# Weight-slab split lead during the start-up and value phase, and the value projection's waits on the normalised input

A Trainium2 kernel in raw Bass, reviewed for correctness before it was run.

## The reference

~~~python
import jax, jax.numpy as jnp
from jax import lax
import numpy as np
D_MODEL = 1024
BATCH = 1
SEQ = 512
DEPTH = 1
MEM_LEN = 256
EPS = 1e-6
NSA_HEADS = 8
NSA_KV_GROUPS = 2
NSA_HEAD_DIM = 128
CMP_BLOCK = 32
CMP_STRIDE = 16
CMP_HIDDEN = 256
SEL_BLOCK = 64
N_SELECT = 16
WINDOW = 512
Q_BLOCK = 128
ROPE_THETA = 500000.0
ROT_DIM = NSA_HEAD_DIM // 4
RET_HEADS = 4
RET_QK_DIM = 64
RET_V_DIM = 128
RET_CHUNK = 128
RET_THETA = 10000.0
MEM_HEADS = 4
MEM_HEAD_DIM = 128
NSA_WIDTH = NSA_HEADS * NSA_HEAD_DIM
RET_WIDTH = RET_HEADS * RET_V_DIM
MEM_WIDTH = MEM_HEADS * MEM_HEAD_DIM
MIX_WIDTH = NSA_WIDTH + RET_WIDTH + MEM_WIDTH
NSA_KV_WIDTH = NSA_KV_GROUPS * NSA_HEAD_DIM
IN_SPLITS = (NSA_WIDTH, 3 * 2 * NSA_KV_WIDTH, 3 * NSA_HEADS, RET_HEADS * RET_QK_DIM,
             RET_HEADS * RET_QK_DIM, RET_WIDTH, MEM_WIDTH, MIX_WIDTH)
IN_WIDTH = 6168
kernel_name = "hymba_nsa_retention_memory_layer"
def rms_norm(x, g):
    xf = x.astype(jnp.float32)
    y = xf * lax.rsqrt(jnp.mean(xf * xf, axis=-1, keepdims=True) + EPS)
    return (y * g.astype(jnp.float32)).astype(x.dtype)
def rotary(x, pos, rot_dim, theta):
    half = rot_dim // 2
    inv_freq = theta ** (-jnp.arange(half, dtype=jnp.float32) / half)
    ang = pos.astype(jnp.float32)[..., None] * inv_freq
    cos, sin = jnp.cos(ang), jnp.sin(ang)
    x1 = x[..., :half].astype(jnp.float32)
    x2 = x[..., half:rot_dim].astype(jnp.float32)
    out = jnp.concatenate([x1 * cos - x2 * sin, x1 * sin + x2 * cos,
                           x[..., rot_dim:].astype(jnp.float32)], axis=-1)
    return out.astype(x.dtype)
def masked_softmax(s, mask):
    s = jnp.where(mask, s.astype(jnp.float32), -jnp.inf)
    m = jnp.max(s, axis=-1, keepdims=True)
    m = jnp.where(jnp.isfinite(m), m, 0.0)
    p = jnp.exp(s - m)
    return p / jnp.maximum(jnp.sum(p, axis=-1, keepdims=True), 1e-30)
def compress_blocks(k, pos_emb, w1, w2):
    B, G, T, dh = k.shape
    n_cmp = (T - CMP_BLOCK) // CMP_STRIDE + 1
    idx = np.arange(n_cmp)[:, None] * CMP_STRIDE + np.arange(CMP_BLOCK)[None, :]
    blocks = k[:, :, idx] + pos_emb.astype(k.dtype)
    h = jax.nn.gelu(blocks.reshape(B, G, n_cmp, CMP_BLOCK * dh) @ w1)
    return h @ w2
def nsa_heads(q, k_cmp, v_cmp, k_slc, v_slc, k_win, v_win, gates,
              cmp_pos_k, cmp_w1_k, cmp_w2_k, cmp_pos_v, cmp_w1_v, cmp_w2_v):
    B, G, R, T, dh = q.shape
    scale = dh ** -0.5
    t = np.arange(T)
    n_cmp = (T - CMP_BLOCK) // CMP_STRIDE + 1
    cmp_start = np.arange(n_cmp) * CMP_STRIDE
    kc = compress_blocks(k_cmp, cmp_pos_k, cmp_w1_k, cmp_w2_k)
    vc = compress_blocks(v_cmp, cmp_pos_v, cmp_w1_v, cmp_w2_v)
    s = jnp.einsum('bgrtd,bgnd->bgrtn', q, kc) * scale
    p_cmp = masked_softmax(s, (cmp_start + CMP_BLOCK - 1)[None, :] <= t[:, None])
    o_cmp = jnp.einsum('bgrtn,bgnd->bgrtd', p_cmp.astype(vc.dtype), vc)
    n_sb = T // SEL_BLOCK
    sel_start = np.arange(n_sb) * SEL_BLOCK
    overlap = np.clip(np.minimum(cmp_start[:, None] + CMP_BLOCK, sel_start[None, :] + SEL_BLOCK)
                      - np.maximum(cmp_start[:, None], sel_start[None, :]), 0, None)
    overlap = jnp.asarray(overlap.astype(np.float32) / CMP_BLOCK)
    imp = jnp.einsum('bgrtn,nj->bgtj', p_cmp, overlap)
    blk = np.arange(n_sb)[None, :]
    cur = (t // SEL_BLOCK)[:, None]
    forced = (blk == 0) | (blk == cur) | (blk == cur - 1)
    valid = blk * SEL_BLOCK <= t[:, None]
    imp = jnp.where(forced, jnp.inf, jnp.where(valid, imp, -jnp.inf))
    n_sel = min(N_SELECT, n_sb)
    _, sel_idx = lax.top_k(imp, n_sel)
    kb_slc = k_slc.reshape(B, G, n_sb, SEL_BLOCK, dh)
    vb_slc = v_slc.reshape(B, G, n_sb, SEL_BLOCK, dh)
    k_win_pad = jnp.pad(k_win, ((0, 0), (0, 0), (WINDOW, 0), (0, 0)))
    v_win_pad = jnp.pad(v_win, ((0, 0), (0, 0), (WINDOW, 0), (0, 0)))
    nqb = T // Q_BLOCK
    gather = jax.vmap(lambda kg, ig: kg[ig])
    def one_block(item):
        b = item // nqb
        t0 = (item % nqb) * Q_BLOCK
        qb = lax.dynamic_slice_in_dim(q[b], t0, Q_BLOCK, axis=2)
        tq = t0 + jnp.arange(Q_BLOCK)
        idx = lax.dynamic_slice_in_dim(sel_idx[b], t0, Q_BLOCK, axis=1)
        ks = gather(kb_slc[b], idx).reshape(G, Q_BLOCK, n_sel * SEL_BLOCK, dh)
        vs = gather(vb_slc[b], idx).reshape(G, Q_BLOCK, n_sel * SEL_BLOCK, dh)
        kpos = (idx[..., None] * SEL_BLOCK + jnp.arange(SEL_BLOCK)).reshape(G, Q_BLOCK, -1)
        s_sl = jnp.einsum('grqd,gqkd->grqk', qb, ks) * scale
        p_sl = masked_softmax(s_sl, (kpos <= tq[None, :, None])[:, None])
        o_sl = jnp.einsum('grqk,gqkd->grqd', p_sl.astype(vs.dtype), vs)
        kw = lax.dynamic_slice_in_dim(k_win_pad[b], t0, Q_BLOCK + WINDOW, axis=1)
        vw = lax.dynamic_slice_in_dim(v_win_pad[b], t0, Q_BLOCK + WINDOW, axis=1)
        kwpos = t0 - WINDOW + jnp.arange(Q_BLOCK + WINDOW)
        rel = tq[:, None] - kwpos[None, :]
        mask_w = (rel >= 0) & (rel < WINDOW) & (kwpos[None, :] >= 0)
        s_w = jnp.einsum('grqd,gkd->grqk', qb, kw) * scale
        p_w = masked_softmax(s_w, mask_w)
        o_w = jnp.einsum('grqk,gkd->grqd', p_w.astype(vw.dtype), vw)
        return o_sl, o_w
    o_slc, o_win = lax.map(one_block, jnp.arange(B * nqb))
    def unblock(o):
        return o.reshape(B, nqb, G, R, Q_BLOCK, dh).transpose(0, 2, 3, 1, 4, 5).reshape(B, G, R, T, dh)
    o_slc, o_win = unblock(o_slc), unblock(o_win)
    g = gates.reshape(B, T, 3, G, R).transpose(2, 0, 3, 4, 1)[..., None]
    o = g[0] * o_cmp + g[1] * o_slc + g[2] * o_win
    return o.transpose(0, 3, 1, 2, 4).reshape(B, T, G * R * dh)
def retention_heads(q, k, v, pos, gn_gain):
    B, H, T, dk = q.shape
    dv = v.shape[-1]
    q = rotary(q, pos, dk, RET_THETA)
    k = rotary(k, pos, dk, RET_THETA) * (dk ** -0.5)
    log_gamma = jnp.log1p(-(2.0 ** (-5.0 - jnp.arange(H, dtype=jnp.float32))))
    C = RET_CHUNK
    n = jnp.arange(C, dtype=jnp.float32)
    diff = n[:, None] - n[None, :]
    decay = jnp.where(diff >= 0, jnp.exp(log_gamma[:, None, None] * jnp.maximum(diff, 0.0)), 0.0)
    xi = jnp.exp(log_gamma[:, None] * (n + 1.0))[..., None]
    zeta = jnp.exp(log_gamma[:, None] * (C - 1.0 - n))[..., None]
    gamma_c = jnp.exp(log_gamma * C)[:, None, None]
    nc = T // C
    def to_chunks(a):
        return a.reshape(B, H, nc, C, a.shape[-1]).transpose(2, 0, 1, 3, 4)
    def step(state, inp):
        qc, kc, vc = inp
        inner = jnp.einsum('bhnd,bhmd->bhnm', qc, kc) * decay
        out = (jnp.einsum('bhnm,bhme->bhne', inner, vc)
               + jnp.einsum('bhnd,bhde->bhne', qc, state) * xi)
        state = state * gamma_c + jnp.einsum('bhmd,bhme->bhde', kc * zeta, vc)
        return state, out
    state0 = jnp.zeros((B, H, dk, dv), jnp.float32)
    _, o = lax.scan(step, state0, (to_chunks(q), to_chunks(k), to_chunks(v)))
    o = o.transpose(1, 0, 3, 2, 4).reshape(B, T, H, dv).astype(jnp.float32)
    mu = jnp.mean(o, axis=-1, keepdims=True)
    var = jnp.mean(jnp.square(o - mu), axis=-1, keepdims=True)
    o = ((o - mu) * lax.rsqrt(var + EPS)).reshape(B, T, H * dv) * gn_gain.astype(jnp.float32)
    return o.astype(v.dtype)
def memory_heads(qm, mem_n, w_mem_kv):
    B, M, _ = mem_n.shape
    kv = (mem_n @ w_mem_kv).reshape(B, M, 2, MEM_HEADS, MEM_HEAD_DIM)
    km, vm = kv[:, :, 0], kv[:, :, 1]
    s = jnp.einsum('bthd,bmhd->bhtm', qm, km) * (MEM_HEAD_DIM ** -0.5)
    p = jax.nn.softmax(s.astype(jnp.float32), axis=-1)
    o = jnp.einsum('bhtm,bmhd->bthd', p.astype(vm.dtype), vm)
    return o.reshape(B, qm.shape[1], MEM_WIDTH)
def hybrid_layer(x, mem, positions, norm_pre, w_in, cmp_pos_k, cmp_w1_k, cmp_w2_k,
                 cmp_pos_v, cmp_w1_v, cmp_w2_v, ret_gn, mem_norm, w_mem_kv, w_out, norm_post):
    B, T, _ = x.shape
    h = rms_norm(x, norm_pre)
    z = h @ w_in
    q_nsa, kv_nsa, g_nsa, q_ret, k_ret, v_ret, q_mem, gate = jnp.split(
        z, list(np.cumsum(IN_SPLITS)[:-1]), axis=-1)
    R = NSA_HEADS // NSA_KV_GROUPS
    q_nsa = q_nsa.reshape(B, T, NSA_KV_GROUPS, R, NSA_HEAD_DIM).transpose(0, 2, 3, 1, 4)
    q_nsa = rotary(q_nsa, positions[:, None, None, :], ROT_DIM, ROPE_THETA)
    kvn = kv_nsa.reshape(B, T, 3, 2, NSA_KV_GROUPS, NSA_HEAD_DIM).transpose(2, 3, 0, 4, 1, 5)
    kpos = positions[:, None, :]
    k_cmp = rotary(kvn[0, 0], kpos, ROT_DIM, ROPE_THETA)
    k_slc = rotary(kvn[1, 0], kpos, ROT_DIM, ROPE_THETA)
    k_win = rotary(kvn[2, 0], kpos, ROT_DIM, ROPE_THETA)
    gates = jax.nn.sigmoid(g_nsa).reshape(B, T, 3, NSA_HEADS)
    o_nsa = nsa_heads(q_nsa, k_cmp, kvn[0, 1], k_slc, kvn[1, 1], k_win, kvn[2, 1], gates,
                      cmp_pos_k, cmp_w1_k, cmp_w2_k, cmp_pos_v, cmp_w1_v, cmp_w2_v)
    q_ret = q_ret.reshape(B, T, RET_HEADS, RET_QK_DIM).transpose(0, 2, 1, 3)
    k_ret = k_ret.reshape(B, T, RET_HEADS, RET_QK_DIM).transpose(0, 2, 1, 3)
    v_ret = v_ret.reshape(B, T, RET_HEADS, RET_V_DIM).transpose(0, 2, 1, 3)
    o_ret = retention_heads(q_ret, k_ret, v_ret, positions[:, None, :], ret_gn)
    o_mem = memory_heads(q_mem.reshape(B, T, MEM_HEADS, MEM_HEAD_DIM), rms_norm(mem, mem_norm), w_mem_kv)
    mixed = jnp.concatenate([o_nsa, o_ret, o_mem], axis=-1) * jax.nn.silu(gate)
    y = mixed @ w_out
    return x + rms_norm(y, norm_post)
def setup_inputs(seed: int = 0) -> dict:
    key = jax.random.key(seed)
    ks = jax.random.split(key, 20)
    f32 = jnp.float32
    def w(k, shape, fan_in):
        return jax.random.normal(k, shape, f32) * (fan_in ** -0.5)
    def gain(k, shape):
        return 1.0 + 0.05 * jax.random.normal(k, shape, f32)
    x = jax.random.normal(ks[0], (BATCH, SEQ, D_MODEL), f32)
    mem = jax.random.normal(ks[1], (BATCH, MEM_LEN, D_MODEL), f32)
    offsets = jax.random.randint(ks[2], (BATCH, 1), 0, 1024, dtype=jnp.int32)
    positions = (offsets + jnp.arange(SEQ, dtype=jnp.int32)[None, :]).astype(jnp.int32)
    L = DEPTH
    return {
        "x": x,
        "mem": mem,
        "positions": positions,
        "norm_pre": gain(ks[3], (L, D_MODEL)),
        "w_in": w(ks[4], (L, D_MODEL, IN_WIDTH), D_MODEL),
        "cmp_pos_k": 0.1 * jax.random.normal(ks[5], (L, CMP_BLOCK, NSA_HEAD_DIM), f32),
        "cmp_w1_k": w(ks[6], (L, CMP_BLOCK * NSA_HEAD_DIM, CMP_HIDDEN), CMP_BLOCK * NSA_HEAD_DIM),
        "cmp_w2_k": w(ks[7], (L, CMP_HIDDEN, NSA_HEAD_DIM), CMP_HIDDEN),
        "cmp_pos_v": 0.1 * jax.random.normal(ks[8], (L, CMP_BLOCK, NSA_HEAD_DIM), f32),
        "cmp_w1_v": w(ks[9], (L, CMP_BLOCK * NSA_HEAD_DIM, CMP_HIDDEN), CMP_BLOCK * NSA_HEAD_DIM),
        "cmp_w2_v": w(ks[10], (L, CMP_HIDDEN, NSA_HEAD_DIM), CMP_HIDDEN),
        "ret_gn": gain(ks[11], (L, RET_WIDTH)),
        "mem_norm": gain(ks[12], (L, D_MODEL)),
        "w_mem_kv": w(ks[13], (L, D_MODEL, 2 * MEM_WIDTH), D_MODEL),
        "w_out": w(ks[14], (L, MIX_WIDTH, D_MODEL), MIX_WIDTH),
        "norm_post": gain(ks[15], (L, D_MODEL)),
    }
def reference(x, mem, positions, norm_pre, w_in, cmp_pos_k, cmp_w1_k, cmp_w2_k,
              cmp_pos_v, cmp_w1_v, cmp_w2_v, ret_gn, mem_norm, w_mem_kv, w_out, norm_post):
    for layer in range(DEPTH):
        x = hybrid_layer(x, mem, positions, norm_pre[layer], w_in[layer],
                         cmp_pos_k[layer], cmp_w1_k[layer], cmp_w2_k[layer],
                         cmp_pos_v[layer], cmp_w1_v[layer], cmp_w2_v[layer],
                         ret_gn[layer], mem_norm[layer], w_mem_kv[layer],
                         w_out[layer], norm_post[layer])
    return x
_drawn_inputs = setup_inputs
def setup_inputs(seed=0):
    import zlib
    import numpy as np
    out = dict(_drawn_inputs(seed))
    spreads = {}
    factors = {'cmp_pos_k': 64.0,
     'mem_norm': 8.0,
     'cmp_w1_k': 6.692,
     'cmp_w2_k': 6.772,
     'cmp_pos_v': 8.0,
     'cmp_w1_v': 2.682,
     'ret_gn': 8.0}
    for name, (base, spread) in spreads.items():
        noise = np.random.default_rng([zlib.crc32(name.encode()), seed]).standard_normal(out[name].shape)
        drawn = base * np.exp(spread * noise) if base else spread * noise
        out[name] = __import__('jax').numpy.asarray(drawn.astype(out[name].dtype))
    for name, factor in factors.items():
        out[name] = (out[name] * factor).astype(out[name].dtype)
    return out
~~~

## The kernel before

This version passed the check below.

Parts that the change does not touch are left out, as marked.

~~~python
import math
from contextlib import ExitStack
import numpy as np
import concourse.bass as bass
from concourse import mybir
F32 = mybir.dt.float32
F32R = mybir.dt.float32r
I32 = mybir.dt.int32
ACT = mybir.ActivationFunctionType
ALU = mybir.AluOpType
AX = mybir.AxisListType
P = 128
D = 1024
T = 512
MEM = 256
EPS = 1e-6
DH = 128
GROUPS, PER_GROUP = 2, 4
HEADS = GROUPS * PER_GROUP
RET_HEADS, RET_QK, RET_V = 4, 64, 128
MEM_HEADS = 4
CMP_BLOCK, CMP_STRIDE, CMP_HIDDEN = 32, 16, 256
N_CMP = (T - CMP_BLOCK) // CMP_STRIDE + 1
CMP_COLS = 32
ROT_DIM = DH // 4
NSA_THETA, RET_THETA = 500000.0, 10000.0
SCALE = DH ** -0.5
NEG = -2.0 ** 100
KT = D // P
TT = T // P
MT = MEM // P
MIX_TILES = HEADS + RET_HEADS + MEM_HEADS
NSA0, RET0, MEM0 = 0, HEADS, HEADS + RET_HEADS
VP = 4
VC = 256
GC = 3 * HEADS // VP
VW = VC + GC
SLAB = 4 * VW
RING = 4
MIX_RING = 3
LEAD = 3
MIX_LEAD = 2
KEYS = CMP_COLS + 2 * T
W1_C = 4
BLK_N = GROUPS * N_CMP
BLK_W = CMP_BLOCK * BLK_N + (P - BLK_N)
OUT_ORDER = [*range(RET0, MIX_TILES), *range(NSA0, RET0)]
C_Q, C_KV, C_G = 0, HEADS * DH, HEADS * DH + 6 * GROUPS * DH
C_RQ = C_G + 3 * HEADS
C_RK = C_RQ + RET_HEADS * RET_QK
C_RV = C_RK + RET_HEADS * RET_QK
C_MQ = C_RV + RET_HEADS * RET_V
C_GATE = C_MQ + MEM_HEADS * DH
def kv_col(branch, kv, group):
    return C_KV + ((branch * 2 + kv) * GROUPS + group) * DH
S_GPRE, S_GMEM, S_GN = 0, KT, 2 * KT
S_FREQ = S_GN + RET_HEADS
S_POS = S_FREQ + 4
S_W2 = S_POS + 2 * CMP_BLOCK
S_COLS = S_W2 + 2 * 2 * DH
def schedule():
    s = [("norm", "mem", 0)]
    for h in range(MEM_HEADS):
        s += [("slab", "memk", h), ("square", "x", h)]
    for v in range(4):
        s += [("slab", "memv", v)]
        if v < 2:
            s += [("scale", "x", 2 * v), ("scale", "x", 2 * v + 1)]
    s += [("norm", "x", 0)]
    s += [("slab", "v", 0), ("angles", "rot", 0), ("slab", "v", 1), ("tables", "rot", 0)]
    s += [("slab", "v", v) for v in range(2, 2 * VP)]
    s += [("slab", "memq", h) for h in range(MEM_HEADS)]
    beside = {1: ("retq", 0), 2: ("retq", 1), 4: ("retk", 0), 5: ("retk", 1), 7: ("kc", 0)}
    for u in range(2 * MEM_HEADS):
        s += [("mem", "att", u)] + ([("late", *beside[u])] if u in beside else [])
    s += [("mem", "flush", 0)]
    for h, (kind, n) in enumerate([("kc", 1), ("vc", 0), ("vc", 1), ("ks", 0)]):
        s += [("ret", "scores", h)]
        if h:
            s += [("ret", "values", h - 1)]
        if h > 1:
            s += [("ret", "turn", h - 2)]
        s += [("slab", kind, n)]
    s += [("ret", "values", RET_HEADS - 1), ("ret", "turn", RET_HEADS - 2)]
    s += [("sum", "k", 0), ("blocks", "k", 0), ("slab", "gate", MEM0), ("ret", "turn", RET_HEADS - 1), ("slab", "ks", 1)]
    for n, fill in enumerate([("gate", MEM0 + 1), ("kw", 0), ("gate", MEM0 + 2), None]):
        s += [("slab", "w1k", 2 * n), ("slab", "w1k", 2 * n + 1)] + ([("slab", *fill)] if fill else [])
        if n == 1:
            s += [("sum", "v", 0)]
    s += [("hidden", "k", 0), ("blocks", "v", 0), ("slab", "kw", 1), ("mlp", "k", 0)]
    for n, fill in enumerate([("gate", MEM0 + 3), ("gate", RET0), ("q", 0), None]):
        s += [("slab", "w1v", 2 * n), ("slab", "w1v", 2 * n + 1)] + ([("slab", *fill)] if fill else [])
    s += [("hidden", "v", 0), ("slab", "q", 1), ("mlp", "v", 0), ("slab", "gate", RET0 + 1)]
    fill = [("q", h) for h in range(2, HEADS)] + [("gate", NSA0), ("gate", NSA0 + 1), ("gate", RET0 + 2)]
    fill += [("gate", NSA0 + 2), ("gate", NSA0 + 3), None, ("gate", RET0 + 3), ("gate", NSA0 + 4), ("gate", NSA0 + 5), None]
    for p in range(GROUPS * TT * 2):
        s += [("pair", "att", p)]
        if fill[p]:
            s += [("late", *fill[p])]
    s += [("pair", "flush", 0)]
    s += [("slab", "gate", NSA0 + h) for h in range(HEADS - 2, HEADS)]
    s += [("slab", "out", n) for n in range(MIX_TILES)]
    return s
SCHEDULE = schedule()
SLABS = [(kind, n) for what, kind, n in SCHEDULE if what in ("slab", "late")]
LATE = {after: slab[1:] for slab, after in zip(SCHEDULE, SCHEDULE[1:]) if slab[0] == "late"}
PAIRS = GROUPS * 2 * TT
def pair_of(p):
    return p // (2 * TT), p % TT, 2 * (p // TT % 2)
def parts_of_step(kind, n, hh):
    if kind == "flush":
        return [(PAIRS - 2, 1), (PAIRS - 1, 0), (PAIRS - 1, 1)][hh]
    p, part = (n - 2, 1) if hh == 0 else (n - 1, 0)
    return (p, part) if p >= 0 else None
def blocks_of_part(p, part):
    i = pair_of(p)[1]
    cut = (i + 1) // 2
    return [-1, *range(cut)] if part == 0 else list(range(cut, i + 1))
def count_uses():
    t = o = 0
    t_used, o_used = {}, {}
    for what, kind, n in SCHEDULE:
# ... lines 123 to 128 left out
        elif what == "mlp":
            t += 2
        elif what == "slab" and kind in ("w1k", "w1v") and n == 0:
            o += 1
        elif what == "pair":
# ... lines 134 to 138 left out
T_USED, O_USED = count_uses()
PJ_KINDS = ("memk", "memq", "retq", "retk", "kc", "vc", "ks", "kw", "q", "gate")
def slab_words(kind):
    return SLAB if kind == "v" else D
def build(nc, x, mem, positions, small, gpost, w_proj, w_val, w_mem, w_cmp, w_out, out):
    ctx = ExitStack()
    with ctx:
# ... lines 146 to 152 left out
        def sem(name):
            return ctx.enter_context(nc.semaphore(name))
# ... lines 155 to 235 left out
        S_Y = MT + TT
        ps = ctx.enter_context(nc.psum_tensor("ps", [P, 8, 512], F32))
        S_, O_, PJ_, T_ = 0, 3, 4, 6
# ... lines 239 to 248 left out
        turned_mem, turned_x = sem("turned_mem"), sem("turned_x")
        mem_hi, x_hi, mem_lo, x_lo = sem("mem_hi"), sem("x_hi"), sem("mem_lo"), sem("x_lo")
        t_full, t_hi = sem("t_full"), sem("t_hi")
        t_drained = [sem("t_drained0"), sem("t_drained1")]
# ... lines 253 to 273 left out
        def turn_bank(kind, k):
            return ps[:, (PJ_ + k) % KT, 0:MEM] if kind == "mem" else ps[:, (2 + k) % KT, :]
        def val_bank(piece):
            return PJ_ if piece % 2 == 0 else 0
        def wait_slab_used(e, kind, n):
            e.wait_ge(slab_used, SLABS.index((kind, n)) + 1)
# ... lines 280 to 294 left out
                e.wait_ge(t_drained[k % 2], k // 2 + 1)
            else:
                p = t // 2 * TT + TT - 1
                e.wait_ge(o_drained, O_USED[("pair", "att", p + 2) if p + 2 < PAIRS else ("pair", "flush", 0)])
        RET_PROJ = [("retq", 0), ("retq", 1), ("retk", 0), ("retk", 1)]
        Z_ORDER = [s for s in SLABS if s[0] in ("retq", "retk", "ks", "kw", "q", "gate")]
        ROT_ORDER = [s for s in SLABS if s[0] in ("kc", "ks", "kw", "q")]
        HI_ORDER = [s for s in SLABS if s[0] in ("ks", "kw", "q")]
        PJ_ORDER = [s for s in SLABS if s[0] in PJ_KINDS]
        Z_INDEX = {s: i for i, s in enumerate(Z_ORDER)}
        ROT_INDEX = {s: i for i, s in enumerate(ROT_ORDER)}
        HI_INDEX = {s: i for i, s in enumerate(HI_ORDER)}
        SPLIT_ORDER = [s for s in PJ_ORDER if s[0] in ("memk", "memq")]
        def wait_pj_drained(e, kind, n):
            j = PJ_ORDER.index((kind, n))
            e.wait_ge(pj_drained[j % 2], j // 2 + 1)
        def pj_bank(kind, n):
            return PJ_ + PJ_ORDER.index((kind, n)) % 2
        def z_key_dst(t_hi_or_lo, kind, n):
            if kind == "q":
                return (q_hi if t_hi_or_lo == "hi" else q_lo)[:, n, :]
            keys = keys_hi if t_hi_or_lo == "hi" else keys_lo
            v = keys[:, n, CMP_COLS:].rearrange("p (j b k) -> p b j k", b=2, k=P)
            return v[:, 0 if kind == "ks" else 1, :, :]
        def blocks_of(t):
            return t.rearrange("p (j k) -> p j k", k=P)
        @block.sync
        def _(sp):
            sp.dma_start(mem_nat[:, :, :], mem.rearrange("(t p) d -> p t d", p=P)).then_inc(ld_mem, 16)
            sp.dma_start(par[:, :], small).then_inc(ld_par, 16)
            src = {}
            for i, s in enumerate([s for s in SLABS if s[0] in ("memq", "retq", "retk", "kc", "vc", "ks", "kw", "q", "gate")]):
                src[s] = w_proj[i]
            for v in range(2 * VP):
                src["v", v] = w_val[v]
            for h in range(MEM_HEADS):
                src["memk", h] = w_mem[h]
                src["memv", h] = w_mem[MEM_HEADS + h]
            for n in range(8):
                src["w1k", n] = w_cmp[n]
                src["w1v", n] = w_cmp[8 + n]
            for n in range(MIX_TILES):
                src["out", n] = w_out[n]
            for n, s in enumerate(SLABS):
                if s == ("out", LEAD - 1):
                    sp.wait_ge(s_full, 2 * MEM_HEADS + 2 * PAIRS)
                    sp.dma_start(x_res[:, :, :], x.rearrange("(t p) d -> p t d", p=P)).then_inc(ld_res, 16)
                    sp.dma_start(gpost_b[:, :], gpost.partition_broadcast(P)).then_inc(ld_post, 16)
                if n >= RING:
                    sp.wait_ge(slab_used, n - RING + 1)
                w = slab_words(s[0])
                sp.dma_start(slab_raw[n % RING][:, 0:w], src[s]).then_inc(slab_loaded[n % RING], 16)
                if n == RING - 1:
                    sp.dma_start(x_nat[:, :, :], x.rearrange("(t p) d -> p t d", p=P)).then_inc(ld_x, 16)
            for u in range(2 * TT):
                t, c = u // 2, slice(u % 2 * T, (u % 2 + 1) * T)
                sp.wait_ge(y_ready, u + 1)
                sp.dma_start(out[t * P:(t + 1) * P, c], y_sb[t % 2][:, c]).then_inc(y_stored[u], 16)
            for u in range(2 * TT):
                sp.wait_ge(y_stored[u], 16)
        @block.gpsimd
        def _(pool):
            count = [0]
            def link(ins):
                count[0] += 1
                ins.then_inc(pool_step, 1)
                pool.wait_ge(pool_step, count[0])
            link(pool.memset(ident[:, :], 0.0))
            pool.affine_select(out=ident[:, :], in_=ident[:, :], compare_op=ALU.not_equal, fill=1.0, base=0,
                               pattern=[[-1, P]], channel_multiplier=1).then_inc(consts_ready, 1)
            pool.memset(power[:, :], -0.5).then_inc(consts_ready, 1)
            def power_of(dst, src, ready, n, signal):
                pool.wait_ge(ready, n)
                pool.wait_ge(consts_ready, 2)
                w = src.shape[-1]
                pool.tensor_tensor(dst, src, power[:, 0:w], ALU.pow).then_inc(signal, 1)
            power_of(rstd[:, 0:MT], meansq[:, 0:MT], meansq_ready, 1, rstd_ready)
            power_of(rstd[:, 2:2 + TT], meansq[:, 2:2 + TT], meansq_ready, 2, rstd_ready)
            link(pool.memset(masks_f[:, :], 0.0))
            cw = TT * CMP_COLS
            for i in range(TT):
                m = masks_f[:, (TT - 1 - i) * CMP_COLS:(TT - i) * CMP_COLS]
                pool.affine_select(out=m, in_=m, compare_op=ALU.is_ge, fill=NEG, base=i * P - (CMP_BLOCK - 1),
                                   pattern=[[-CMP_STRIDE, CMP_COLS]], channel_multiplier=1).then_inc(consts_ready, 1)
            m = masks_f[:, cw:]
            pool.affine_select(out=m, in_=m, compare_op=ALU.is_ge, fill=NEG, base=0,
                               pattern=[[0, 2], [-1, P]], channel_multiplier=1).then_inc(consts_ready, 1)
            pool.memset(vc_hi[:, :, :].bitcast(F32), 0.0).then_inc(consts_ready, 1)
            pool.memset(vc_lo[:, :, :].bitcast(F32), 0.0).then_inc(consts_ready, 1)
# ... lines 384 to 391 left out
            for what, kind, n in SCHEDULE:
                if what in ("slab", "late") and kind in ("retq", "retk"):
                    i = RET_PROJ.index((kind, n))
                    t = z[Z_INDEX[kind, n] % 2]
                    pool.wait_ge(ret_swapped, 4 * (i + 1))
                    pool.wait_ge(rot_ready, 10)
                    pool.tensor_tensor(t[:, :], t[:, :], ret_rot[:, 1, :], ALU.mult).then_inc(ret_sin, 1)
                elif what in ("slab", "late") and kind in ("kc", "ks", "kw", "q"):
                    r = ROT_INDEX[kind, n]
                    t = z_cmp[0:32, n, :] if kind == "kc" else z[Z_INDEX[kind, n] % 2][0:32, :]
# ... lines 402 to 411 left out
        def _(act):
# ... lines 413 to 418 left out
            n_split = [0]
            def split():
                n = n_split[0]
                if n == len(SLABS):
# ... lines 423 to 505 left out
            def project(kind, n):
# ... lines 507 to 515 left out
                elif kind == "v" and n % 2:
                    piece = n // 2
                    bank = val_bank(piece)
                    wait_slab_used(act, "v", n)
                    src = ps[:, bank:bank + 4, :]
                    if piece < 2:
                        act.activation(v_hi[:, :, piece * VC:(piece + 1) * VC], src[:, :, 0:VC], ACT.Copy).then_inc(val_copied, 1)
                    else:
                        act.activation(ret_v[:, :, (piece - 2) * VC:(piece - 1) * VC], src[:, :, 0:VC], ACT.Copy).then_inc(val_copied, 1)
                    if piece:
                        act.wait_ge(val_drained, piece)
                    act.activation(gate_t[:, :, :], src[:, :, VC:VW], ACT.Tanh, scale=0.5).then_inc(val_tanh, 1)
                elif kind in ("retq", "retk"):
# ... lines 529 to 538 left out
                        dst = take_z()[:, :]
                    j = PJ_ORDER.index((kind, n))
                    act.activation(dst, ps[:, PJ_ + j % 2, :], ACT.Copy).then_inc(pj_drained[j % 2], 1)
                    finish_rot()
                    if kind != "vc":
                        pending.append((kind, n))
                elif kind == "gate":
                    finish_rot()
                    wait_slab_used(act, kind, n)
                    t = take_z()
                    act.activation(t[:, :], ps[:, pj_bank(kind, n), :], ACT.Tanh, scale=0.5).then_inc(gate_tanh, 1)
            def late_split(*step):
                if step in LATE:
                    split()
            def late_project(*step):
                if step in LATE:
                    project(*LATE[step])
            def mixed_hi(n):
                if n >= MIX_RING:
                    act.wait_ge(slab_used, SLABS.index(("out", 0)) + n - MIX_RING + 1)
                t = OUT_ORDER[n]
                act.wait_ge(z_done, Z_INDEX["gate", t] + 1)
                act.activation(mix_hi[n % MIX_RING][:, :], mixed[:, t, :], ACT.Copy).then_inc(mix_hi_ready, 1)
            for what, kind, n in SCHEDULE:
                if what == "norm":
                    gain = S_GMEM if kind == "mem" else S_GPRE
                    hi = m_hi if kind == "mem" else h_hi
                    if kind == "mem":
                        act.wait_ge(ld_mem, 16)
                        act.activation(square[:, :], mem_nat[:, 0, :], ACT.Square,
                                       accum_out=sumsq[:, 0:1]).then_inc(squares_done, 1)
                        for _ in range(LEAD):
                            split()
                        act.wait_ge(ld_par, 16)
                    for k in range(KT):
                        src = turn_bank(kind, k)
                        act.wait_ge(turned_mem if kind == "mem" else turned_x, k + 1)
                        act.activation(hi[:, k, :], src, ACT.Copy,
                                       scale=par[:, gain + k:gain + k + 1]).then_inc(mem_hi if kind == "mem" else x_hi, 1)
                    if kind == "x":
                        act.wait_ge(decay_iota, 1)
                        for h in range(RET_HEADS):
                            act.activation(decay[:, h, :], decay_i[:, :], ACT.Exp,
                                           scale=math.log1p(-(2.0 ** (-5 - h)))).then_inc(decay_exp, 1)
                elif what == "square":
                    if n % 2 == 0:
                        act.wait_ge(ld_x, 16)
                        act.wait_ge(squares_done, 1 + n // 2)
                        act.activation(square[:, :], x_nat[:, n, :], ACT.Square,
                                       accum_out=sumsq[:, 2 + n:3 + n]).then_inc(squares_done, 1)
                elif what == "tables":
                    act.wait_ge(consts_ready, 2 + TT + 1)
                    act.activation(ident_r[:, :], ident[:, :], ACT.Copy).then_inc(rounded_ready, 1)
                    act.activation(masks[:, :], masks_f[:, :], ACT.Copy).then_inc(rounded_ready, 1)
                    act.wait_ge(angles_ready, 1)
                    for b in range(4):
                        act.activation(ret_rot[32 * b:32 * b + 32, 0, :], ang[0:32, :], ACT.Sin).then_inc(rot_ready, 1)
                        act.activation(ret_rot[32 * b:32 * b + 32, 1, :], ang[32:64, :], ACT.Sin,
                                       scale=1.0 if b % 2 else -1.0).then_inc(rot_ready, 1)
                    for v in range(2):
                        act.activation(nsa_rot[0:32, v, :], ang[64 + 32 * v:96 + 32 * v, :], ACT.Sin).then_inc(rot_ready, 1)
                elif what == "slab":
                    split()
                    if kind != "out":
                        project(kind, n)
                    elif n + MIX_LEAD < MIX_TILES:
                        mixed_hi(n + MIX_LEAD)
                elif what == "mem" and kind == "att":
                    if n:
                        mem_turned(n - 1)
                    late_split(what, kind, n)
                    mem_exps(n)
                    late_project(what, kind, n)
                    if n:
                        mem_out(n - 1)
                elif what == "mem":
                    mem_turned(2 * MEM_HEADS - 1)
                    late_split(what, kind, n)
                    late_project(what, kind, n)
                    mem_out(2 * MEM_HEADS - 1)
                    t_marks.clear()
                elif what == "rot":
                    finish_rot()
                elif (what, kind) == ("ret", "scores"):
                    t_uses[0] += TT
                elif (what, kind) == ("ret", "values"):
                    o_uses[0] += 1
                elif (what, kind) == ("ret", "turn"):
                    k = take_t()
# ... lines 628 to 684 left out
        def _(dve):
# ... lines 686 to 690 left out
            n_split = [0]
            def split():
                n = n_split[0]
                if n == len(SLABS):
# ... lines 695 to 718 left out
            def mem_front(u):
                s_uses[0] += 1
                dve.wait_ge(s_full, s_uses[0])
                link(dve.tensor_reduce(smax[:, u % 2, 0:2], ps[:, S_, :].rearrange("p (q k) -> p q k", q=2), AX.X, ALU.max))
                dve.tensor_scalar(nbias[:, u % 2, 0:2], smax[:, u % 2, 0:2], -SCALE, None, ALU.mult).then_inc(bias_ready, 1)
            def mem_back(u):
# ... lines 725 to 730 left out
            def head_front(p, hh):
# ... lines 732 to 735 left out
                flat = ps[:, 0:3, :].rearrange("p s c -> p (s c)")
                dve.tensor_reduce(smax[:, u % 2, 0:1], flat[:, 224:256], AX.X, ALU.max)
                view = flat[:, 256:256 + 2 * P * (i + 1)].rearrange("p (j b k) -> p b j k", b=2, k=P)
                link(dve.tensor_reduce(smax[:, u % 2, 1:3], view, AX.XY, ALU.max))
                dve.tensor_scalar(nbias[:, u % 2, 0:3], smax[:, u % 2, 0:3], 0.1 * NEG, -SCALE, ALU.max,
                                  ALU.mult).then_inc(bias_ready, 1)
            def head_back(p, hh):
# ... lines 743 to 746 left out
                c = coef[:, u % 2, 0:3]
                link(dve.tensor_scalar(c, ssum[:, u % 2, 0:3], 1e-30, None, ALU.max))
                link(dve.reciprocal(c, c))
                link(dve.tensor_tensor(c, c, gates[:, i, head:3 * HEADS:HEADS], ALU.mult))
# ... lines 751 to 768 left out
            def project(kind, n):
# ... lines 770 to 780 left out
                elif kind == "v" and n % 2:
                    piece = n // 2
                    bank = val_bank(piece)
                    if piece < 2:
                        c = slice(piece * VC, (piece + 1) * VC)
                        dve.wait_ge(val_tanh, piece + 1)
                        dve.tensor_tensor(v_lo[:, :, c], ps[:, bank:bank + 4, 0:VC], v_hi[:, :, c].bitcast(F32), ALU.subtract)
                    dve.wait_ge(val_tanh, piece + 1)
                    dve.tensor_scalar(gates[:, :, piece * GC:(piece + 1) * GC], gate_t[:, :, :], 1.0, 0.5, ALU.add,
                                      ALU.mult).then_inc(val_drained, 1)
                elif kind in ("retq", "retk"):
# ... lines 792 to 824 left out
                    if kind != "vc":
                        pending.append((kind, n))
                elif kind == "gate":
                    finish_rot()
                    t = z[z_uses[0] % 2]
                    z_uses[0] += 1
                    j = PJ_ORDER.index((kind, n))
                    dve.wait_ge(gate_tanh, gated_by(n))
                    dve.scalar_tensor_tensor(t[:, :], t[:, :], 1.0, ps[:, PJ_ + j % 2, :], ALU.add, ALU.mult).then_inc(pj_drained[j % 2], 1)
                    dve.wait_ge(pj_drained[j % 2], j // 2 + 1)
                    wait_head_out(dve, n)
                    dve.scalar_tensor_tensor(mixed[:, n, :], t[:, :], 0.5, mixed[:, n, :], ALU.mult, ALU.mult).then_inc(z_done, 1)
            def late_split(*step):
                if step in LATE:
                    split()
            def late_project(*step):
                if step in LATE:
                    project(*LATE[step])
            def mixed_lo(n):
                t = OUT_ORDER[n]
                dve.wait_ge(mix_hi_ready, n + 1)
                dve.tensor_tensor(mix_lo[n % MIX_RING][:, :], mixed[:, t, :], mix_hi[n % MIX_RING][:, :].bitcast(F32),
                                  ALU.subtract).then_inc(mix_ready, 1)
            for what, kind, n in SCHEDULE:
                if what == "norm":
                    gain = S_GMEM if kind == "mem" else S_GPRE
                    hi, lo = (m_hi, m_lo) if kind == "mem" else (h_hi, h_lo)
                    if kind == "mem":
                        dve.wait_ge(ld_mem, 16)
                        link(dve.scalar_tensor_tensor(square_v[:, :], mem_nat[:, 1, :], 1.0, mem_nat[:, 1, :], ALU.mult,
                                                      ALU.mult, accum_out=sumsq[:, 1:2]))
                        row_norms(0, MT, 1, 1)
                        for r in range(MT):
                            scale_row(mem_nat, 0, r)
                        split()
                        dve.wait_ge(ld_par, 16)
                    for k in range(KT):
                        dve.wait_ge(mem_hi if kind == "mem" else x_hi, k + 1)
                        dve.scalar_tensor_tensor(lo[:, k, :], turn_bank(kind, k), par[:, gain + k:gain + k + 1],
                                                 hi[:, k, :].bitcast(F32), ALU.mult,
                                                 ALU.subtract).then_inc(mem_lo if kind == "mem" else x_lo, 1)
                    if kind == "mem":
                        for _ in range(LEAD - 1):
                            split()
                elif what == "square":
                    if n % 2:
                        dve.wait_ge(ld_x, 16)
                        link(dve.scalar_tensor_tensor(square_v[:, :], x_nat[:, n, :], 1.0, x_nat[:, n, :], ALU.mult,
                                                      ALU.mult, accum_out=sumsq[:, 2 + n:3 + n]))
                elif what == "scale":
                    if n == 0:
                        row_norms(2, TT, 2, 1 + TT // 2)
                    scale_row(x_nat, 2, n)
                elif what == "angles":
                    dve.wait_ge(ld_pos, 16)
                    link(dve.tensor_copy(posf[:, :], posi[:, :]))
                    dve.wait_ge(ld_par, 16)
                    link(dve.tensor_scalar(ang[:, :], posf[:, :], par[:, S_FREQ:S_FREQ + 1], None, ALU.mult))
                    magic = 12582912.0
                    link(dve.tensor_scalar(turns[:, :], ang[:, :], 1.0 / (2 * math.pi), par[:, S_FREQ + 1:S_FREQ + 2],
                                           ALU.mult, ALU.add))
                    link(dve.tensor_scalar(turns[:, :], turns[:, :], magic, None, ALU.add))
                    link(dve.tensor_scalar(turns[:, :], turns[:, :], magic, None, ALU.subtract))
                    c1 = 6.28125
                    c2 = float(np.float32(round((2 * math.pi - c1) * 2 ** 19) / 2 ** 19))
                    for c in (c1, c2, 2 * math.pi - c1 - c2):
                        link(dve.scalar_tensor_tensor(ang[:, :], turns[:, :], -c, ang[:, :], ALU.mult, ALU.add))
                    link(dve.tensor_scalar(ang[:, :], ang[:, :], par[:, S_FREQ + 2:S_FREQ + 3], None, ALU.add))
                    dve.tensor_scalar(ang[:, :], ang[:, :], 3.1415925, -3.1415925, ALU.min, ALU.max).then_inc(angles_ready, 1)
                elif what == "slab":
                    split()
                    if kind != "out":
                        project(kind, n)
                    elif n + MIX_LEAD < MIX_TILES:
                        mixed_lo(n + MIX_LEAD)
                elif what == "mem" and kind == "att":
                    if n:
                        turned_block(T)
                    mem_front(n)
                    late_split(what, kind, n)
                    mem_back(n)
                    late_project(what, kind, n)
                elif what == "mem":
                    turned_block(T)
                    late_split(what, kind, n)
                    late_project(what, kind, n)
                elif what == "rot":
                    finish_rot()
                elif (what, kind) == ("ret", "scores"):
# ... lines 914 to 1022 left out
        def _(pe):
# ... lines 1024 to 1132 left out
            def fill(chunks):
                if not running:
                    if SLABS[slabs[0]][0] not in PJ_KINDS:
                        return
                    running.append(project(*SLABS[slabs[0]]))
                for _ in range(chunks):
                    if next(running[0], None) is None:
                        return
            def finish_slab():
                for _ in (running.pop() if running else project(*SLABS[slabs[0]])):
                    pass
                slabs[0] += 1
            def project(kind, n):
                s = slabs[0]
                pe.wait_ge(slab_lo_ready, s + 1)
                hi, lo = slab_hi[s % RING], slab_lo[s % RING]
                if kind in PJ_KINDS:
                    j = PJ_ORDER.index((kind, n))
                    if j >= 2:
                        pe.wait_ge(pj_drained[j % 2], j // 2)
                    if j in (4, 5):
                        pe.wait_ge(val_drained, VP - 1)
                    mh, ml, w = (m_hi, m_lo, MEM) if kind == "memk" else (h_hi, h_lo, T)
                    for k in range(KT):
                        c = slice(k * P, (k + 1) * P)
                        if kind == "memk" and n < 2:
                            pe.wait_ge(mem_lo, max(k, n) + 1)
                        ins = product(ps[:, PJ_ + j % 2, 0:w], (hi[:, c], lo[:, c]), (mh[:, k, :], ml[:, k, :]),
                                      k == 0, k == KT - 1)
                        if k < KT - 1:
                            yield True
                elif kind == "memv":
                    if n == 0:
                        pe.wait_ge(mem_lo, KT)
                    for kk in range(2):
                        c = slice(kk * T, (kk + 1) * T)
                        for t in range(MT):
                            r = slice(t * P, (t + 1) * P)
                            k = 2 * n + kk
                            ins = product(ps[:, S_ + t, :], (m_hi[:, k, r], m_lo[:, k, r]), (hi[:, c], lo[:, c]),
                                          k == 0, k == KT - 1)
                elif kind == "v":
                    piece, half = n // 2, n % 2
                    if half == 0:
                        if piece == 0:
                            pe.wait_ge(x_lo, 6)
                        elif piece >= 2:
                            pe.wait_ge(val_drained, piece - 1)
                    elif piece == 0:
                        pe.wait_ge(x_lo, KT)
                    bank = val_bank(piece)
                    for t in range(TT):
                        r = slice(t * P, (t + 1) * P)
                        for kk in range(4):
                            k = 4 * half + kk
                            c = slice(kk * VW, (kk + 1) * VW)
                            ins = product(ps[:, bank + t, 0:VW], (h_hi[:, k, r], h_lo[:, k, r]), (hi[:, c], lo[:, c]),
                                          k == 0, k == KT - 1)
                elif kind in ("w1k", "w1v"):
                    if n == 0:
                        o_bank()
                        pe.wait_ge(blk_ready, 1 if kind == "w1k" else 2)
                    for cc in range(W1_C):
                        c = W1_C * n + cc
                        b = slice(c * BLK_N, c * BLK_N + P)
                        m = slice(cc * CMP_HIDDEN, (cc + 1) * CMP_HIDDEN)
                        ins = product(ps[:, O_, 0:CMP_HIDDEN], (blk_hi[:, b], blk_lo[:, b]), (hi[:, m], lo[:, m]),
                                      c == 0, c == CMP_BLOCK - 1)
                ins.then_inc(slab_used, 1)
            def out_products(n, t, half, s):
                hi, lo = slab_hi[s % RING], slab_lo[s % RING]
                r = slice(t * P, (t + 1) * P)
                c = slice(half * T, (half + 1) * T)
                return product(ps[:, 2 * t + half, :], (mix_hi[n % MIX_RING][:, r], mix_lo[n % MIX_RING][:, r]),
                               (hi[:, c], lo[:, c]), n == 0, n == MIX_TILES - 1)
            for what, kind, n in SCHEDULE:
                if what == "norm":
                    if kind == "mem":
                        pe.wait_ge(consts_ready, 1)
                    pe.wait_ge(normed, MT if kind == "mem" else MT + TT)
                    nat, rows = (mem_nat, MT) if kind == "mem" else (x_nat, TT)
                    for k in range(KT):
                        if kind == "x" and k == 6:
                            pe.wait_ge(memv_drained, 1)
                        if kind == "x" and k == 2:
                            wait_pj_all_drained(pe, MEM_HEADS)
                        dst = turn_bank(kind, k)
                        for r in range(rows):
                            ins = pe.transpose(dst[:, r * P:(r + 1) * P], nat[:, r, k * P:(k + 1) * P], ident[:, :])
                        ins.then_inc(turned_x if kind == "x" else turned_mem, 1)
                elif what in ("slab", "late") and kind != "out":
                    finish_slab()
                elif what == "mem" and kind == "att":
                    if n == 0:
                        pe.wait_ge(val_drained, VP)
                        pe.wait_ge(pj_drained[0], 4)
                        pe.wait_ge(pj_drained[1], 4)
                    if n:
                        k = mem_turn(n - 1)
                    mem_scores(n)
                    fill(2)
# ... lines 1234 to 1327 left out
def kernel(x, mem, positions, norm_pre, w_in, cmp_pos_k, cmp_w1_k, cmp_w2_k, cmp_pos_v, cmp_w1_v, cmp_w2_v,
# ... lines 1329 to 1358 left out
    args = [nc.dram_tensor(k, a.shape, mybir.dt.from_np(a.dtype), kind="ExternalInput").ap() for k, a in arrays.items()]
    out = nc.dram_tensor("y_out", (T, D), F32, kind="ExternalOutput").ap()
# ... lines 1361 to 1364 left out
~~~

## The change

The change takes start-up work off ScalarE and VectorE by splitting two weight slabs ahead instead of three through the memory-projection and value phases. A new `("lead", "slab", 0)` step after the last value slab performs one extra split, so the lead is three again before the attention work. The first value slab no longer waits for six normalised column tiles at once. Each product waits only for its own tile and for the PSUM bank it overwrites, so TensorE starts sooner.

~~~diff
--- before.py
+++ after.py
@@ -37,9 +37,9 @@
 VW = VC + GC
 SLAB = 4 * VW
 RING = 4
 MIX_RING = 3
-LEAD = 3
+LEAD = 2
 MIX_LEAD = 2
 KEYS = CMP_COLS + 2 * T
 W1_C = 4
 BLK_N = GROUPS * N_CMP
@@ -68,8 +68,9 @@
             s += [("scale", "x", 2 * v), ("scale", "x", 2 * v + 1)]
     s += [("norm", "x", 0)]
     s += [("slab", "v", 0), ("angles", "rot", 0), ("slab", "v", 1), ("tables", "rot", 0)]
     s += [("slab", "v", v) for v in range(2, 2 * VP)]
+    s += [("lead", "slab", 0)]
     s += [("slab", "memq", h) for h in range(MEM_HEADS)]
     beside = {1: ("retq", 0), 2: ("retq", 1), 4: ("retk", 0), 5: ("retk", 1), 7: ("kc", 0)}
     for u in range(2 * MEM_HEADS):
         s += [("mem", "att", u)] + ([("late", *beside[u])] if u in beside else [])
@@ -335,9 +336,9 @@
                 src["w1v", n] = w_cmp[8 + n]
             for n in range(MIX_TILES):
                 src["out", n] = w_out[n]
             for n, s in enumerate(SLABS):
-                if s == ("out", LEAD - 1):
+                if s == ("out", LEAD):
                     sp.wait_ge(s_full, 2 * MEM_HEADS + 2 * PAIRS)
                     sp.dma_start(x_res[:, :, :], x.rearrange("(t p) d -> p t d", p=P)).then_inc(ld_res, 16)
                     sp.dma_start(gpost_b[:, :], gpost.partition_broadcast(P)).then_inc(ld_post, 16)
                 if n >= RING:
@@ -579,8 +580,10 @@
                         act.wait_ge(decay_iota, 1)
                         for h in range(RET_HEADS):
                             act.activation(decay[:, h, :], decay_i[:, :], ACT.Exp,
                                            scale=math.log1p(-(2.0 ** (-5 - h)))).then_inc(decay_exp, 1)
+                elif what == "lead":
+                    split()
                 elif what == "square":
                     if n % 2 == 0:
                         act.wait_ge(ld_x, 16)
                         act.wait_ge(squares_done, 1 + n // 2)
@@ -865,8 +868,10 @@
                                                  ALU.subtract).then_inc(mem_lo if kind == "mem" else x_lo, 1)
                     if kind == "mem":
                         for _ in range(LEAD - 1):
                             split()
+                elif what == "lead":
+                    split()
                 elif what == "square":
                     if n % 2:
                         dve.wait_ge(ld_x, 16)
                         link(dve.scalar_tensor_tensor(square_v[:, :], x_nat[:, n, :], 1.0, x_nat[:, n, :], ALU.mult,
@@ -1173,11 +1178,9 @@
                                           k == 0, k == KT - 1)
                 elif kind == "v":
                     piece, half = n // 2, n % 2
                     if half == 0:
-                        if piece == 0:
-                            pe.wait_ge(x_lo, 6)
-                        elif piece >= 2:
+                        if piece >= 2:
                             pe.wait_ge(val_drained, piece - 1)
                     elif piece == 0:
                         pe.wait_ge(x_lo, KT)
                     bank = val_bank(piece)
@@ -1185,8 +1188,10 @@
                         r = slice(t * P, (t + 1) * P)
                         for kk in range(4):
                             k = 4 * half + kk
                             c = slice(kk * VW, (kk + 1) * VW)
+                            if n == 0:
+                                pe.wait_ge(x_lo, max(kk, t + 2) + 1)
                             ins = product(ps[:, bank + t, 0:VW], (h_hi[:, k, r], h_lo[:, k, r]), (hi[:, c], lo[:, c]),
                                           k == 0, k == KT - 1)
                 elif kind in ("w1k", "w1v"):
                     if n == 0:
~~~

## The check

The check is the build for the chip, then a run in the instruction-level simulator with its race detector on. The run must end, and the outputs must be finite and agree with the reference within bounds. The ways it can end:

A. it passes
B. a data race: two accesses to the same memory (SBUF, PSUM or DRAM) that nothing orders, a PSUM bank conflict among them
C. a semaphore race: a wait that different increments can meet, or an increment or clear that is not ordered with a wait and can change what the wait sees
D. deadlock or hang: instructions wait on each other for ever, whether the build finds the cycle, the simulator stops, or the run times out
E. NaN or inf turns up in an output or on the way
F. wrong values: finite, but they differ from the reference by more than the check allows
G. a read of memory that was never written or still holds another tile's data, or an access out of bounds
H. the build refuses the kernel: no space, an operand or instruction that the hardware rules do not allow, or a check of the builder such as low-precision accumulation
I. the chip stops the program with an error

## The review, before the run

**PSUM banks in the first value slab (most at stake).** `turn_bank("x", k)` is bank `(2 + k) % KT`, so k = 2..5 occupy banks 4..7. Value piece 0 has `val_bank(0) = PJ_ = 4` and writes bank `4 + t`, which held tile k = t + 2. ScalarE reads that bank for `hi`. VectorE reads it for `lo` after `dve.wait_ge(... x_hi, k + 1)`, so `x_lo >= t + 3` covers both readers.

The operand `h_hi/h_lo[:, kk, r]` needs `x_lo >= kk + 1`. The new line `pe.wait_ge(x_lo, max(kk, t + 2) + 1)` is the larger of the two.
- t=0 gives 3, 3, 3, 4.
- t=1 gives 4 throughout.
- t=2 gives 5 throughout.
- t=3 gives 6 throughout.

While TensorE writes bank 4, the other two engines may still read banks 5, 6, 7, 0 and 1. These are different banks, as the Trainium skill's PSUM page requires. `first_mm` clears only the bank it writes. All eight transposes precede slab v0 in TensorE's program order, so no transpose lands later in banks 4..7.

**Other value slabs.** `n == 0` is only piece 0, half 0. Slab v1 still reaches `elif piece == 0: pe.wait_ge(x_lo, KT)`, because that `elif` belongs to `if half == 0`. Piece 1 writes banks 0..3, which held k = 6, 7, 0, 1, after that wait. Pieces 2 and 3 keep `val_drained, piece - 1`.

**The `x_lo` semaphore.** VectorE alone increments it, in order. The `mem_lo` waits in `memk` already use the same pattern.

**Split counts.** ScalarE splits `range(LEAD)` = 2 in the memory norm. VectorE splits 1 + (LEAD - 1) = 2. Sixteen slabs (4 memk, 4 memv, 8 v) bring both to 18. The lead step makes 19, so slab step 16 (memq 0) splits slab 19 as before. The total number of attempts is unchanged, and `n == len(SLABS)` guards the tail.

**Progress with a lead of two.** Step s splits slab s + 2 before projecting slab s, so TensorE's `slab_lo_ready, s + 1` was served two steps earlier. Slab v0 (index 8) is split at step 6, before the x norm. Splitting slab 18 at the lead step needs slab 14 (v6) retired. That slab needs only `val_drained` 2, which VectorE gives at v3, and its own split at step 12. There is no cycle. In the lines shown, `fill` starts ahead only in the memory-attention phase, where the lead is three again.

**Ring reuse.** A shorter lead gives more slack on `slab_hi/lo[n % RING]`. The loads still wait `slab_used, n - RING + 1`.

**Ordering once implied by the third split.** In the early phase, step s used to imply slab s - 1 retired, and now implies only s - 2. The x norm waits on `turned_x`, which follows all memv work on TensorE. Odd value projections wait `wait_slab_used(act, "v", n)`, and VectorE follows through `val_tanh`. The angle and table writes therefore lose no order they could have needed.

**New schedule entry.** ScalarE and VectorE have a branch for `what == "lead"`. The `SLABS` filter and the shown GpSimd branches test `what` against "slab" and "late", so they ignore it. `LATE` is unaffected. Steps such as "angles" already pass TensorE with no visible branch.

**Residual load.** `("out", LEAD - 1)` with 3 and `("out", LEAD)` with 2 both mean `("out", 2)`.

**Numerics, shapes, memory.** No operand, shape, allocation or accumulation order changes in the shown code.

**Least trusted place.** The bodies of `split` and the memk/memv drains are not shown. A use of `LEAD` there, or a drain that leaned on the third split, would matter. The drains read products of their own slab, which the old lead did not cover either, so they must carry their own waits.

Chances: A 91%, B 3%, C 1%, D 2%, E 0.5%, F 1%, G 0.5%, H 0.5%, I 0.5%.

Forecast: A

## The result

The version passed the check.

## Which parts matter

Each of these was run through the same check:

- the change without its part at lines 41 to 41 (from `LEAD = 3`) of the kernel before: passed the check
- the change without its part at lines 72 to 72 (from `s += [("slab", "memq", h) for h in range(MEM_HEADS)]`) of the kernel before: passed the check
- the change without its part at lines 1177 to 1189 (from `if piece == 0:`) of the kernel before: passed the check

## Why

The change passed, and so did three variants, each with one part left out: `LEAD` kept at 3, no `("lead", "slab", 0)` step, and the old `pe.wait_ge(x_lo, 6)`. None of these three parts is needed for the rest to pass the check. The other parts (the two `lead` branches and the residual-load condition) were not removed on their own. No timing is shown, so any gain in speed is not settled.

**First value slab against the normalised-input banks.** `turn_bank("x", k)` puts tile k in bank `(2 + k) % KT`, so tiles 2 to 5 lie in banks 4 to 7. Value piece 0 writes `bank + t` with bank 4, so output t overwrites the bank of tile t + 2.

ScalarE reads that bank for `h_hi`. VectorE reads it for `h_lo` after `dve.wait_ge(mem_hi if kind == "mem" else x_hi, k + 1)`. A count of t + 3 on `x_lo` therefore covers both readers. The operands need kk + 1.

`pe.wait_ge(x_lo, max(kk, t + 2) + 1)` takes the larger value: 3, 3, 3, 4 for t = 0, then 4, 5 and 6 for the later t. The last value equals the old wait of 6, so the new form moves only the earlier products forward. VectorE alone raises `x_lo`, once per tile in order, so a count names a definite set of tiles.

A wait of `kk + 1` alone would let the first product write bank 4 at a count of 1, while tile 2 there may still be awaited or read. The same wait on `x_hi` would leave VectorE's read of the bank uncovered. Neither slip was run.

**Second value slab.** `elif piece == 0: pe.wait_ge(x_lo, KT)` still pairs with `if half == 0`. Had it been indented under that branch, the first slab would have waited for all 8 tiles, which covers both slabs but undoes the early start. Had it been dropped, the second slab would have started with only 6 tiles guaranteed, while it reads tiles 4 to 7. Neither was run. The wait also clears banks 0 to 3, which held tiles 6, 7, 0 and 1, before piece 1 writes them.

**Split counts.** ScalarE makes `LEAD` splits in the memory norm, and VectorE makes one plus `LEAD - 1`. Both start at 2. Sixteen slab steps (4 memk, 4 memv, 8 v) bring them to 18 and the new step to 19, so the first memq step (slab 16) splits slab 19, three ahead.

Both engines have the `elif what == "lead"` branch. With it on ScalarE only, that engine's count would run one ahead of VectorE's until the slabs run out at `len(SLABS)` (not run).

**Lead and ring.** The variant without the new step keeps a lead of two to the end. The variant with `LEAD = 3` plus the step has a lead of four from memq on, the full `RING`. Both ended and passed, and the kernel before passed with three, so a lead of two, three or four from memq on passes this check in this schedule. The body of `split` is left out above, so the exact line that protects `slab_hi` and `slab_lo` cannot be quoted. For the raw slabs it is `sp.wait_ge(slab_used, n - RING + 1)`.

**Residual load.** The old `("out", LEAD - 1)` and the new `("out", LEAD)` both name `("out", 2)`. In the `LEAD = 3` variant, if this line kept its new form, the load moves to `("out", 3)`, which also passed.

The runs do not test two parts removed together, and no failing neighbour is shown to mark the edge of the margin.

## On a chip

The Trainium skill's PSUM page says that two engines on one bank and quadrant at once raise an error rather than stall. The new wait lets TensorE write bank 4 while the other engines may still read nearby banks, and by the code these are always different banks. Whether TensorE really starts earlier on a chip, and what that is worth, rests on nothing shown.

## The review in hindsight

The forecast was right. The deciding step was the first one: it mapped `turn_bank` onto banks 4 to 7, matched each `bank + t` to tile t + 2, and found that `x_lo` covers both readers because VectorE's read follows `x_hi`. The numbers it gave for each t agree with the code.

The split count (2 + 16 + 1 = 19) and the equality of the two `("out", ...)` conditions were also worked out correctly.

One support was weaker than it looked. The review wrote "`fill` starts ahead only in the memory-attention phase, where the lead is three again", as though the restored lead mattered there. The run without the new step kept a lead of two through that phase and passed, so the restored lead was not needed there to pass the check. The lines shown also do not settle the word "only", since part of TensorE's loop is left out.

The place it trusted least, the unseen bodies of `split` and the drains, caused no trouble in any run.

## What to carry to other kernels

When one coarse wait is split into a wait per product, work out at least two needs for each product: the operand it reads and every reader of the bank it overwrites. Where one semaphore counts both needs, as `x_lo` does here because VectorE's read of each tile follows ScalarE's, the wait must take at least the larger count. Readers that nothing orders must each be covered before the write. When a prefetch constant changes, count the calls on each engine and look for every other expression that uses the constant. Here the residual-load condition had to move with it to stay at the same slab.
